# A change to a kernel

A Trainium2 kernel in Tile for eight cores. Each change is traced through the code before it is run; then its result is given, and at the end why.

## The inputs

From the reference program:

~~~python
D_MODEL = 2048
BATCH = 1
SEQ = 256
DEPTH = 1
DA_HEADS = 8
DA_HEAD_DIM = 64
DA_V_DIM = 2 * DA_HEAD_DIM
NSA_HEADS = 16
NSA_KV_GROUPS = 4
NSA_HEADS_PER_GROUP = NSA_HEADS // NSA_KV_GROUPS
NSA_HEAD_DIM = 64
CMP_BLOCK = 32
CMP_STRIDE = 16
CMP_HIDDEN = 256
SLC_BLOCK = 64
SLC_TOPK = 16
N_LOCAL_BLOCKS = 2
WINDOW = 512
Q_BLOCK = 128
REL_BUCKETS = 32
REL_MAX_DIST = 128
REL_HEADS = DA_HEADS + NSA_HEADS
PEER_HEADS = 8
PEER_NKEYS = 128
PEER_EXPERTS = PEER_NKEYS * PEER_NKEYS
PEER_KEY_DIM = 128
PEER_TOPK = 16
PEER_CHUNK = 128
DN_ALPHA = (2 * DEPTH) ** 0.25
DN_BETA = (8 * DEPTH) ** -0.25
LN_EPS = 1e-5
NEG = -1e30
FORCE_SCORE = 1e4
DA_QK_W = DA_HEADS * 2 * DA_HEAD_DIM
DA_V_W = DA_HEADS * DA_V_DIM
NSA_Q_W = NSA_HEADS * NSA_HEAD_DIM
NSA_KV_W = NSA_KV_GROUPS * NSA_HEAD_DIM
NSA_GATE_W = 3 * NSA_HEADS
IN_SIZES = (DA_QK_W, DA_QK_W, DA_V_W, NSA_Q_W, NSA_KV_W, NSA_KV_W, NSA_KV_W, NSA_KV_W, NSA_KV_W, NSA_KV_W, NSA_GATE_W, D_MODEL, D_MODEL)
~~~

The reference program's inputs, by name, type and shape, before any split over the cores:

~~~text
x: bfloat16 [1, 256, 2048]
w_in: bfloat16 [1, 2048, 9776]
da_lam_q: bfloat16 [1, 2, 64]
da_lam_k: bfloat16 [1, 2, 64]
da_subln_g: bfloat16 [1, 128]
cmp_pe_k: bfloat16 [1, 32, 64]
cmp_w1_k: bfloat16 [1, 2048, 256]
cmp_w2_k: bfloat16 [1, 256, 64]
cmp_pe_v: bfloat16 [1, 32, 64]
cmp_w1_v: bfloat16 [1, 2048, 256]
cmp_w2_v: bfloat16 [1, 256, 64]
w_branch_da: bfloat16 [1, 1024, 2048]
w_branch_nsa: bfloat16 [1, 1024, 2048]
w_out: bfloat16 [1, 2048, 2048]
ln1_g: bfloat16 [1, 2048]
ln1_b: bfloat16 [1, 2048]
peer_wq: bfloat16 [1, 2048, 1024]
peer_subkey1: bfloat16 [1, 128, 64]
peer_subkey2: bfloat16 [1, 128, 64]
peer_u: bfloat16 [1, 16384, 2048]
peer_v: bfloat16 [1, 16384, 2048]
ln2_g: bfloat16 [1, 2048]
ln2_b: bfloat16 [1, 2048]
rel_bias: bfloat16 [32, 24]
~~~

## The kernel

This version passes the check below. Parts that the changes do not touch are left out, as marked.

~~~python
import numpy as np
import concourse.bass as bass
from concourse import mybir
BF = mybir.dt.bfloat16
F32 = mybir.dt.float32
U32 = mybir.dt.uint32
AF = mybir.ActivationFunctionType
ALU = mybir.AluOpType
AX = mybir.AxisListType
GROUPS = [list(range(8))]
AXES = ("core_a", "core_b", "hbm")
ALPHA = 2.0 ** 0.25
NEG = -1e30
EPS = 1e-5
GC = 2.0 * 0.7978845608028654
def input_shard_spec():
    return {
        "peer_u": (None, AXES, None),
        "peer_v": (None, AXES, None),
        "w_branch_da": (None, None, AXES),
        "w_branch_nsa": (None, None, AXES),
        "w_out": (None, None, AXES),
        "peer_wq": (None, None, AXES),
    }
def _buckets():
    dist = np.arange(256)
    n = dist.astype(np.float32)
    nf = np.maximum(n, np.float32(1))
    large = 16 + (
        np.log(nf / np.float32(16)) / np.float32(np.log(8.0)) * np.float32(16)
    ).astype(np.int32)
    large = np.minimum(large, 31)
    return np.where(dist < 16, dist, large)
def _consts():
    bf = mybir.dt.np(BF)
    c = np.zeros((128, 768), np.float32)
    c[:, 0:128] = np.eye(128)
# ... lines 38 to 41 left out
    for qt in range(2):
# ... lines 43 to 52 left out
    for j in range(383):
        d = 255 - j
        if d >= 0:
            m[bk[d], j] = 1.0
        else:
            m[32, j] = 1.0
    return c.astype(bf), m.astype(bf)
def kernel(tc, ins, outs):
    nc = tc.nc
    V, S, P, T, Q = nc.vector, nc.scalar, nc.gpsimd, nc.tensor, nc.sync
    pid = nc.partition_id()
    pidh = pid // 2
    cst_np, m_np = _consts()
    cst_d = nc.inline_tensor(cst_np, name="cst_tab")
    m_d = nc.inline_tensor(m_np, name="bkt_tab")
    w_in = ins["w_in"][0]
    with tc.sbuf_pool(name="keep", bufs=1) as kp, tc.sbuf_pool(name="ring", bufs=1) as rg:
        NA, NU = 10, 16
        def col(w, c0, n):
            return w[:, bass.ds(c0, n)].rearrange("(k p) c -> p k c", p=128)
        def slot(shape):
            return rg.tile(shape, BF, name="ra", bufs=NA)
        def big(shape):
            return rg.tile(shape, BF, name="big", bufs=5)
        cst = kp.tile([128, 768], BF, name="cst")
        ident = cst[:, 0:128]
        anti = cst[:, 128:256]
        iota = cst[:, 256:384]
        bk = kp.tile([33, 384], BF, name="bk")
        tab = kp.tile([33, 3], BF, name="tab")
        V.memset(tab[32:33, :], NEG)
        xT = big([128, 16, 256])
        V.memset(xT[:, 0, 0:2], 0.0)
        oT = kp.tile([128, 2, 256], BF, name="oT")
        sg = kp.tile([128, 4, 256], BF, name="sg")
        ones = kp.tile([128, 1], BF, name="ones")
        V.memset(ones[:], 1.0)
        avg8 = kp.tile([8, 128], F32, name="avg8")
        V.memset(avg8[:], 1.0 / 2048.0)
        idf = kp.tile([128, 128], F32, name="idf")
        epst = kp.tile([128, 1], F32, name="epst")
        V.memset(epst[:], EPS)
        one = kp.tile([128, 1], F32, name="one")
        V.memset(one[:], 1.0)
        psum = tc.psum_pool(name="psf", bufs=1)
        pq = psum.__enter__()
        class PS:
            NB = {"acc": 2, "log": 2, "wtp": 1, "tp": 1, "ut": 2}
            def tile(self, shape, dt, name):
                return pq.tile(shape, dt, name=name, bufs=self.NB[name])
        pp = PS()
        front = tc.sbuf_pool(name="front", bufs=1)
        fp = front.__enter__()
        S.preload_act_table_set("natural_log_exp_and_others")
        ET = mybir.EngineType
        xn = [slot([128, 2048]) for _ in range(2)]
        lqk = fp.tile([128, 2, 2, 64], BF, name="lqk")
        subg = fp.tile([128, 1], BF, name="subg")
        pen = fp.tile([32, 2, 64], BF, name="pen")
        ldm = tc.manual_schedule(engines={ET.Pool, ET.SP})
        ldm.__enter__()
        warm = kp.tile([128, 512], BF, name="warm")
        V.memset(warm[:], 0.0)
        tabf = fp.tile([32, 24], BF, name="tabf")
        Q.dma_start(out=tabf[:], in_=ins["rel_bias"][:, :])
        S.dma_start(out=bk[:], in_=m_d[:, :])
        S.dma_start(out=xn[1][:], in_=ins["x"][0][128:256, :])
        Q.dma_start(out=cst[:], in_=cst_d[:, :])
        Q.dma_start(out=xn[0][:], in_=ins["x"][0][0:128, :])
        pv = nc.vector.partition_id()
        V.tensor_copy(tab[0:32, 0:1], tabf[:, bass.ds(pv, 1)])
        V.tensor_copy(tab[0:32, 1:3], tabf[:, bass.ds(pv * 2 + 8, 2)])
        bps = pp.tile([3, 384], F32, name="acc")
        T.matmul(bps[:], lhsT=tab[:], rhs=bk[:], start=True, stop=True)
        bsb = fp.tile([3, 384], BF, name="bsb")
        V.tensor_copy(bsb[:], bps[:])
        def keep_warm(ps, n):
            for _ in range(n):
                T.matmul(ps, lhsT=warm[:, 0:ps.shape[0]], rhs=warm[:, 0:ps.shape[1]], start=True, stop=True)
        wps = pp.tile([128, 512], F32, name="acc")
        keep_warm(wps[:], 8)
        vecd = nc.dram_tensor("biasvec", [3, 384], BF, kind="Internal")
        Q.dma_start(out=vecd[:, :], in_=bsb[:])
        V.tensor_copy(idf[:], ident)
        trev = fp.tile([128, 3, 256], BF, name="trev")
        P.dma_start(out=pen[:, 0, :], in_=ins["cmp_pe_k"][0])
        P.dma_start(out=pen[:, 1, :], in_=ins["cmp_pe_v"][0])
        def col_load(out, c0, n):
            Q.dma_start(out=out, in_=col(w_in, c0, n))
        def wl(parts):
            t = slot([128, 16, 128])
            o = 0
            for c0, n in parts:
                col_load(t[:, :, o:o + n], c0, n)
                o += n
            return t
        def kvoff(kind):
            return pidh * 64 + (4096 + 256 * kind)
        w1 = []
        def w1_load():
            l8 = len(w1)
            t = slot([128, 8, 256])
            for i, nm in enumerate(("cmp_w1_k", "cmp_w1_v")):
                Q.dma_start(out=t[64 * i:64 * i + 64],
                            in_=ins[nm][0][l8 * 512:l8 * 512 + 512, :].rearrange("(l d) c -> d l c", d=64))
            w1.append(t)
        wqn = wl([(pid * 128 + 3072, 128)])
        Q.dma_start(out=trev[:], in_=bass.AP(vecd, 0, [[1, 128], [384, 3], [1, 256]]))
        wkk = wl([(kvoff(2), 64), (kvoff(4), 64)])
        wgs = fp.tile([128, 16, 6], BF, name="wgs")
        col_load(wgs[:], pid * 6 + 5632, 6)
        wkv = wl([(kvoff(0), 64), (kvoff(1), 64)])
        wqd = wl([(pid * 128, 128)])
        w1_load()
        w1_load()
        w1_load()
        w1_load()
        wkd = wl([(pid * 128 + 1024, 128)])
        wmg = [[], []]
        wb = [None, None]
        def wmg_load(b):
            for hk in range(2):
                t = slot([128, 8, 256])
                Q.dma_start(out=t[:], in_=w_in[hk * 1024:hk * 1024 + 1024, bass.ds(pid * 256 + (5680 + 2048 * b), 256)]
                            .rearrange("(k p) c -> p k c", p=128))
                wmg[b].append(t)
        wmg_load(1)
        wv = big([128, 16, 256])
        col_load(wv[:, :, 128:192], kvoff(3), 64)
        col_load(wv[:, :, 192:256], kvoff(5), 64)
        col_load(wv[:, :, 0:128], pid * 128 + 2048, 128)
        wmg_load(0)
        for b in (1, 0):
            nm = ("w_branch_da", "w_branch_nsa")[b]
            wb[b] = kp.tile([128, 8, 256], BF, name=nm + "_s")
            Q.dma_start(out=wb[b][:], in_=ins[nm][0].rearrange("(k p) c -> p k c", p=128))
        uns = []
        bulk = []
        def bulk_load(out, in_, after=None):
            h = out.shape[1] // 2
            for s in (slice(0, h), slice(h, 2 * h)):
                ld = Q.dma_start(out=out[:, s], in_=in_[:, s])
                if after is not None:
                    tc.add_manual_dep(ld.ins, after.ins.name, mybir.DependencyInfo(
                        mybir.DependencyClass.Sync, mybir.DependencyReason.DATA), reason="background load")
                    after = None
                if len(bulk) >= 3:
                    tc.add_manual_dep(ld.ins, bulk[-3].ins.name, mybir.DependencyInfo(
                        mybir.DependencyClass.Sync, mybir.DependencyReason.DATA), reason="background load")
                bulk.append(ld)
        def uload(n):
            for _ in range(n):
                e = len(uns)
                un = slot([128, 2048])
                bulk_load(un[:], ins["peer_u"][0][e * 128:(e + 1) * 128, :])
                uns.append(un)
        uload(3)
        wo = kp.tile([128, 16, 256], BF, name="wo")
        for hk in range(2):
            bulk_load(wo[:, hk * 8:hk * 8 + 8, :],
                      ins["w_out"][0][hk * 1024:hk * 1024 + 1024, :].rearrange("(k p) c -> p k c", p=128))
        wq = kp.tile([128, 16, 128], BF, name="wq")
        uload(2)
        bulk_load(wq[:], ins["peer_wq"][0].rearrange("(k p) c -> p k c", p=128))
        uload(5)
        w2k = fp.tile([128, 2, 64], BF, name="w2k")
        P.dma_start(out=w2k[:], in_=ins["cmp_w2_k"][0].rearrange("(k p) d -> p k d", p=128))
        w2v = fp.tile([128, 2, 64], BF, name="w2v")
        P.dma_start(out=w2v[:], in_=ins["cmp_w2_v"][0].rearrange("(k p) d -> p k d", p=128))
        P.dma_start(out=lqk[:, 0], in_=ins["da_lam_q"][0:1].to_broadcast([128, 2, 64]))
        P.dma_start(out=lqk[:, 1], in_=ins["da_lam_k"][0:1].to_broadcast([128, 2, 64]))
        P.dma_start(out=subg[:], in_=ins["da_subln_g"][0].rearrange("(p a) -> p a", a=1))
        sk = kp.tile([128, 2, 64], BF, name="sk")
        P.dma_start(out=sk[:, 0, :], in_=ins["peer_subkey1"][0])
        P.dma_start(out=sk[:, 1, :], in_=ins["peer_subkey2"][0])
        lno = kp.tile([128, 2, 2], BF, name="lno")
        P.dma_start(out=lno[:, 0, :], in_=ins["ln1_g"][0][bass.ds(pid * 256, 256)].rearrange("(k p) -> p k", p=128))
        P.dma_start(out=lno[:, 1, :], in_=ins["ln1_b"][0][bass.ds(pid * 256, 256)].rearrange("(k p) -> p k", p=128))
        ln2 = kp.tile([128, 2, 256], BF, name="ln2")
        for i, nm in enumerate(("ln2_g", "ln2_b")):
            P.dma_start(out=ln2[:, i, :], in_=ins[nm][0].rearrange("(q o c) -> q o c", q=8, o=1).to_broadcast([8, 16, 256]))
        subgf = fp.tile([128, 1], F32, name="subgf")
        P.tensor_copy(out=subgf[:], in_=subg[:])
# ... lines 236 to 238 left out
        for tt in range(2):
            for g in range(2):
                tp = pp.tile([128, 8, 128], BF, name="log")
                for k in range(8):
                    kk_ = g * 8 + k
                    T.transpose(tp[:, k, :], xn[tt][:, kk_ * 128:(kk_ + 1) * 128], ident)
                if g == 0:
                    V.tensor_copy(xT[:, g * 8:g * 8 + 8, tt * 128:(tt + 1) * 128], tp[:])
                else:
                    S.copy(xT[:, g * 8:g * 8 + 8, tt * 128:(tt + 1) * 128], tp[:])
        def projT(lhs, w=0, tag="acc"):
            ps = pp.tile([128, 256], F32, name=tag)
            keep_warm(ps[:], w)
            for k in range(16):
                T.matmul(ps[:], lhsT=lhs(k), rhs=xT[:, k, :], start=(k == 0), stop=(k == 15))
            return ps
        def diag(scal, nm):
            d = fp.tile([128, 128], BF, name=nm)
            V.tensor_scalar(out=d[:], in0=ident, scalar1=scal, scalar2=None, op0=ALU.mult)
            return d
        def softmax(ls, nm):
            mxn = fp.tile([128, 2], F32, name="mx" + nm)
            pr = fp.tile([128, 2, 256], BF, name="pr" + nm)
            sm = fp.tile([128, 2], F32, name="sm" + nm)
            for m in range(2):
                nk = ls[m].shape[-1]
                V.tensor_reduce(out=mxn[:, m:m + 1], in_=ls[m], axis=AX.X, op=ALU.max, negate=True)
                S.activation(out=pr[:, m, 0:nk], in_=ls[m], func=AF.Exp,
                             bias=mxn[:, m:m + 1], accum_out=sm[:, m:m + 1])
            return pr, sm
        def logits(nk, qs, q, k, m, tr, tag, w=0):
            lm = pp.tile([128, 256], F32, name=tag)
            keep_warm(lm[:], w)
            T.matmul(lm[:, 0:nk], lhsT=q[64 * m:64 * m + 64, qs], rhs=k[64 * m:64 * m + 64, 0:nk],
                     start=True, stop=False)
            T.matmul(lm[:, 0:nk], lhsT=anti, rhs=trev[:, tr, 256 - nk:256], start=False, stop=True)
            return lm[:, 0:nk]
        def qsl(qt):
            return slice(qt * 128, qt * 128 + 128)
        nlam = fp.tile([128, 1], F32, name="nlam")
        qd = fp.tile([128, 256], BF, name="qd")
        kd = fp.tile([128, 256], BF, name="kd")
        qnf = fp.tile([128, 256], F32, name="qnf")
        qn = fp.tile([128, 256], BF, name="qn")
        qsw = fp.tile([128, 256], BF, name="qsw")
        kk = fp.tile([128, 256], BF, name="kk")
        vn = fp.tile([128, 2, 256], BF, name="vn")
        gsg = fp.tile([128, 2, 6], F32, name="gsg")
        kB = fp.tile([128, 272], BF, name="kB")
        kA = fp.tile([128, 256], BF, name="kA")
        def proj_v(c0, tts=(0, 1)):
            for tt in tts:
                ps = pp.tile([128, 512], F32, name="log" if c0 else "acc")
                ps = ps[:, 0:128]
                for k in range(16):
                    T.matmul(ps, lhsT=xT[:, k, tt * 128:(tt + 1) * 128], rhs=wv[:, k, c0:c0 + 128],
                             start=(k == 0), stop=(k == 15))
                if tt == 0 and c0 == 0:
                    V.tensor_copy(vn[:, tt, c0:c0 + 128], ps)
                else:
                    S.copy(vn[:, tt, c0:c0 + 128], ps)
        def lam():
            lpr = fp.tile([128, 2, 64], F32, name="lpr")
            V.tensor_tensor(out=lpr[:], in0=lqk[:, 0], in1=lqk[:, 1], op=ALU.mult)
            lsm = fp.tile([128, 2], F32, name="lsm")
            V.tensor_reduce(out=lsm[:], in_=lpr[:], axis=AX.X, op=ALU.add)
            S.activation(out=lsm[:], in_=lsm[:], func=AF.Exp)
            V.tensor_tensor(out=nlam[:], in0=lsm[:, 1:2], in1=lsm[:, 0:1], op=ALU.subtract)
            V.tensor_scalar(out=nlam[:], in0=nlam[:], scalar1=-0.2, scalar2=None, op0=ALU.add)
        def da(qt):
            nkb = qt + 1
            nk = 128 * nkb
            qs = qsl(qt)
            pr, rs = softmax([logits(nk, qs, qd, kd, m, 0, ("log", "acc")[qt]) for m in range(2)], f"d{qt}")
            yield
            V.reciprocal(rs[:], rs[:])
            w2_ = fp.tile([128, 1], F32, name=f"w2_{qt}")
            V.tensor_tensor(out=w2_[:], in0=rs[:, 1:2], in1=nlam[:], op=ALU.mult)
            d0 = diag(rs[:, 0:1], f"d0{qt}")
            d1 = diag(w2_[:], f"d1{qt}")
            yield
            wt_ps = pp.tile([128, 2, 128], F32, name="wtp")
            for kb in range(nkb):
                T.matmul(wt_ps[:, kb, :], lhsT=pr[:, 0, kb * 128:kb * 128 + 128], rhs=d0[:], start=True, stop=False)
                T.matmul(wt_ps[:, kb, :], lhsT=pr[:, 1, kb * 128:kb * 128 + 128], rhs=d1[:], start=False, stop=True)
            wt = fp.tile([128, 2, 128], BF, name=f"wt{qt}")
            V.tensor_copy(wt[:, 0:nkb, :], wt_ps[:, 0:nkb, :])
            yield
            o_ps = pp.tile([128, 128], F32, name=("tp", "acc")[qt])
            for kb in range(nkb):
                T.matmul(o_ps[:], lhsT=wt[:, kb, :], rhs=vn[:, kb, 0:128], start=(kb == 0), stop=(kb == nkb - 1))
            junk = fp.tile([128, 128], BF, name="junk")
            ssq = fp.tile([128, 1], F32, name=f"ssq{qt}")
            S.activation(out=junk[:], in_=o_ps[:], func=AF.Square, accum_out=ssq[:])
            S.activation(out=ssq[:], in_=ssq[:], func=AF.Ln, scale=1.0 / 128.0, bias=epst[:])
            S.activation(out=ssq[:], in_=ssq[:], func=AF.Exp, scale=-0.5)
            on = fp.tile([128, 128], BF, name=f"on{qt}")
            V.tensor_scalar(out=on[:], in0=o_ps[:], scalar1=ssq[:], scalar2=0.8, op0=ALU.mult, op1=ALU.mult)
            yield
            ot_ps = pp.tile([128, 128], BF, name=("wtp", "tp")[qt])
            T.transpose(ot_ps[:], on[:], ident)
            V.tensor_scalar(out=oT[:, 0, qs], in0=ot_ps[:], scalar1=subgf[:], scalar2=None, op0=ALU.mult)
            yield
        cm = {}
        def cmp():
            hp = fp.tile([16, 2, 256], F32, name="hp")
            pss = [pp.tile([16, 256], F32, name="ut") for _ in range(2)]
            for l in range(32):
                src = kA if l < 16 else kB
                for i in range(2):
                    T.matmul(pss[i][:], lhsT=src[64 * i:64 * i + 64, l:l + 241:16],
# ... lines 350 to 352 left out
            V.tensor_copy(hp[:, 0, :], pss[0][:])
            S.copy(hp[:, 1, :], pss[1][:])
            yield
            hpw = pp.tile([128, 512], F32, name="tp")
# ... lines 357 to 362 left out
            hx = fp.tile([128, 4, 15], F32, name="hx")
            V.tensor_copy(hx[:], hps[:, :, 0:15])
            hu = fp.tile([128, 4, 15], F32, name="hu")
            V.tensor_tensor(out=hu[:], in0=hx[:], in1=hx[:], op=ALU.mult)
            V.tensor_scalar(out=hu[:], in0=hu[:], scalar1=0.044715, scalar2=1.0, op0=ALU.mult, op1=ALU.add)
            V.tensor_tensor(out=hu[:], in0=hu[:], in1=hx[:], op=ALU.mult)
            V.tensor_scalar(out=hu[:], in0=hu[:], scalar1=-50.0, scalar2=None, op0=ALU.max)
            S.activation(out=hu[:], in_=hu[:], func=AF.Exp, scale=-GC)
# ... lines 371 to 373 left out
            hTk = fp.tile([128, 2, 15], F32, name="hTk")
            V.tensor_tensor(out=hTk[:], in0=hu[:, 0:2], in1=hx[:, 0:2], op=ALU.mult)
            hTv = fp.tile([128, 2, 15], BF, name="hTv")
            V.tensor_tensor(out=hTv[:], in0=hu[:, 2:4], in1=hx[:, 2:4], op=ALU.mult)
            yield
            kps = pp.tile([128, 16], F32, name="tp")
# ... lines 380 to 382 left out
            kcc = fp.tile([128, 16], F32, name="kcc")
            V.tensor_copy(kcc[:, 0:15], kps[:, 0:15])
            vps = pp.tile([15, 64], F32, name="wtp")
            for j in range(2):
                T.matmul(vps[:], lhsT=hTv[:, j, :], rhs=w2v[:, j, :], start=(j == 0), stop=(j == 1))
            vcc = fp.tile([15, 64], BF, name="vcc")
            S.copy(vcc[:], vps[:])
            cm["k"], cm["v"] = kcc, vcc
            yield
            lcps = [pp.tile([128, 2, 16], F32, name=nm) for nm in ("wtp", "tp")]
            for qt in range(2):
                for i in range(2):
                    T.matmul(lcps[i][:, qt, 0:15], lhsT=qnf[64 * i:64 * i + 64, qsl(qt)],
                             rhs=kcc[64 * i:64 * i + 64, 0:15], start=True, stop=True)
            lcs = fp.tile([128, 2, 2, 15], F32, name="lcs")
# ... lines 398 to 400 left out
            cmx = fp.tile([128, 4], F32, name="cmx")
            lv = lcs[:].rearrange("p a b c -> p (a b) c")
            V.tensor_reduce(out=cmx[:], in_=lv, axis=AX.X, op=ALU.max)
            V.tensor_tensor(out=lv, in0=lv, in1=cmx[:].unsqueeze(2).to_broadcast([128, 4, 15]), op=ALU.subtract)
            S.activation(out=lv, in_=lv, func=AF.Exp)
            yield
            pcb = fp.tile([128, 4, 16], BF, name="pcb")
            for qt in range(2):
                V.tensor_tensor(out=pcb[:, 2 * qt:2 * qt + 2, 0:15], in0=lcs[:, qt],
                                in1=cst[:, 416 + 16 * qt:416 + 16 * qt + 15].unsqueeze(1).to_broadcast([128, 2, 15]),
                                op=ALU.mult)
            csm = fp.tile([128, 4], F32, name="csm")
            V.tensor_reduce(out=csm[:], in_=pcb[:, :, 0:15], axis=AX.X, op=ALU.add)
            V.tensor_scalar(out=csm[:], in0=csm[:], scalar1=1e-30, scalar2=None, op0=ALU.max)
            V.reciprocal(csm[:], csm[:])
            V.tensor_tensor(out=csm[:].rearrange("p (a b) -> p a b", a=2), in0=csm[:].rearrange("p (a b) -> p a b", a=2),
                            in1=gsg[:, :, 0::3], op=ALU.mult)
            dcs = [diag(csm[:, g:g + 1], f"dc{g}") for g in range(4)]
            yield
            cps = pp.tile([16, 4, 128], F32, name="wtp")
            for g in range(4):
                T.matmul(cps[0:15, g, :], lhsT=pcb[:, g, 0:15], rhs=dcs[g][:], start=True, stop=True)
            pct = fp.tile([16, 4, 128], BF, name="pct")
            S.copy(pct[0:15], cps[0:15])
            cm["p"] = pct
            yield
        pts = [fp.tile([128, 2, 2, 2, 128], BF, name=f"pt{qt}") for qt in range(2)]
        def nsa(qt, i):
            nkb = qt + 1
            nk = 128 * nkb
            pr, rs = softmax([logits(nk, qsl(qt), qn if b == i else qsw, kk, b, 1 + i, ("log", "acc")[i], 4 - 4 * min(qt + i + b, 1)) for b in range(2)], f"n{i}{qt}")
            yield
            V.reciprocal(rs[:], rs[:])
            V.tensor_tensor(out=rs[:], in0=rs[:], in1=gsg[:, qt, 3 * i + 1:3 * i + 3], op=ALU.mult)
            dbs = [diag(rs[:, b:b + 1], f"db{i}{b}") for b in range(2)]
            yield
            p_ps = pp.tile([128, 2, 2, 128], F32, name="wtp" if i == 0 else "tp")
            for b in range(2):
                for kb in range(nkb):
                    T.matmul(p_ps[:, b, kb, :], lhsT=pr[:, b, kb * 128:kb * 128 + 128], rhs=dbs[b][:],
                             start=True, stop=True)
            if i == 0:
                V.tensor_copy(pts[qt][:, i, :, 0:nkb, :], p_ps[:, :, 0:nkb, :])
            else:
                S.copy(pts[qt][:, i, :, 0:nkb, :], p_ps[:, :, 0:nkb, :])
            yield
        def nsa_out(qt):
            nkb = qt + 1
            on_ps = pp.tile([128, 128], F32, name="ut")
            for i in range(2):
                oo = on_ps[64 * i:64 * i + 64, :]
                for b in range(2):
                    for kb in range(nkb):
                        T.matmul(oo, lhsT=vn[:, kb, 128 + 64 * b:192 + 64 * b], rhs=pts[qt][:, i, b, kb, :],
                                 start=(b == 0 and kb == 0), stop=False)
                T.matmul(oo, lhsT=cm["v"][:], rhs=cm["p"][0:15, 2 * qt + i, :], start=False, stop=True)
            if qt == 0:
                V.tensor_copy(oT[:, 1, qsl(qt)], on_ps[:])
            else:
                S.copy(oT[:, 1, qsl(qt)], on_ps[:])
        gps = {}
        def gate_mm(b, jt, q):
            if q == 0:
                gps[b, jt] = pp.tile([128, 256], F32, name="log" if b == jt else "ut")
            for k in range(4 * q, 4 * q + 4):
                T.matmul(gps[b, jt][:], lhsT=wmg[b][k // 8][:, k % 8, jt * 128:jt * 128 + 128], rhs=xT[:, k, :],
                         start=(k == 0), stop=(k == 15))
        sges = {}
        def gate_cl(b, jt):
            sges[b, jt] = fp.tile([128, 256], F32, name="sge", bufs=4)
            V.tensor_scalar(out=sges[b, jt][:], in0=gps[b, jt][:], scalar1=-80.0, scalar2=None, op0=ALU.max)
        def gate_ev(b, jt):
            sge = sges[b, jt]
            S.activation(out=sge[:], in_=sge[:], func=AF.Exp, scale=-1.0)
            S.activation(out=sge[:], in_=sge[:], func=AF.Ln, bias=one[:])
            S.activation(out=sg[:, b * 2 + jt, :], in_=sge[:], func=AF.Exp, scale=-1.0)
        def allgather(dst, src, repeat, **kw):
            with tc.collective(replica_groups=GROUPS, shared_outs=[dst], sems=1) as cc:
                (sem,) = cc.sems
                inc = cc.remote_dma_broadcast_einops(dst, src, remote_sem=sem, repeat=repeat, **kw)
                cc.wait_inc(sem, inc, acquire=[dst])
        def alltoall(dst, src, rearrange, **kw):
            with tc.collective(replica_groups=GROUPS, shared_outs=[dst], sems=1) as cc:
                (sem,) = cc.sems
                inc = cc.remote_dma_broadcast_einops(dst, src, remote_sem=sem, rearrange=rearrange, **kw)
                cc.wait_inc(sem, inc, acquire=[dst])
        sel16 = fp.tile([16, 16], F32, name="sel16")
        V.tensor_copy(sel16[:], cst[0:16, 464:480])
        w2kf = fp.tile([128, 2, 2, 64], F32, name="w2kf")
        P.tensor_copy(out=w2kf[:, :, 0, :], in_=w2k[:])
        P.tensor_copy(out=w2kf[:, :, 1, :], in_=w2k[:])
        da0, da1, cg = da(0), da(1), cmp()
        n = [[nsa(qt, i) for i in range(2)] for qt in range(2)]
        oall = big([128, 2, 8, 256])
        ps = projT(lambda k: wqn[:, k, :])
        S.activation(out=qn[:], in_=ps[:], func=AF.Copy, scale=0.125)
        V.tensor_scalar(out=qnf[:], in0=ps[:], scalar1=0.125, scalar2=None, op0=ALU.mult)
        ps = pp.tile([128, 256], F32, name="acc")
        keep_warm(ps[:], 4)
        T.matmul(ps[:], lhsT=cst[:, 512:640], rhs=qn[:], start=True, stop=True)
        V.tensor_copy(qsw[:], ps[:])
        pps = pp.tile([128, 32], BF, name="tp")
        T.transpose(pps[:], pen[:].rearrange("p a d -> p (a d)"), ident[0:32, 0:32])
        V.tensor_copy(kA[:, 240:256], pps[:, 0:16])
        V.tensor_copy(kB[:, 256:272], pps[:, 16:32])
        ps = projT(lambda k: wkk[:, k, :], 9)
        S.copy(kk[:], ps[:])
        next(n[0][0])
        ps = pp.tile([128, 2, 8], F32, name="acc")
        for tt in range(2):
            for k in range(16):
                T.matmul(ps[:, tt, 0:6], lhsT=xT[:, k, tt * 128:(tt + 1) * 128], rhs=wgs[:, k, :],
                         start=(k == 0), stop=(k == 15))
        V.tensor_scalar(out=gsg[:], in0=ps[:, :, 0:6], scalar1=-80.0, scalar2=None, op0=ALU.max)
        S.activation(out=gsg[:], in_=gsg[:], func=AF.Exp, scale=-1.0)
        V.tensor_scalar(out=gsg[:], in0=gsg[:], scalar1=1.0, scalar2=None, op0=ALU.add)
        V.reciprocal(gsg[:], gsg[:])
        next(n[0][1])
        next(n[0][0])
        ps = projT(lambda k: wkv[:, k, :], 0, "ut")
        V.tensor_copy(kB[:, 0:256], ps[:])
        S.copy(kA[:, 0:240], ps[:, 0:240])
        next(n[0][0])
        next(n[0][1])
        next(n[1][0])
        next(n[0][1])
        next(n[1][1])
        next(n[1][0])
        ps = projT(lambda k: wqd[:, k, :], 0, "ut")
        V.tensor_scalar(out=qd[:], in0=ps[:], scalar1=0.125, scalar2=None, op0=ALU.mult)
        next(n[1][0])
        next(n[1][1])
        next(cg)
        lam()
        next(n[1][1])
        next(cg)
        next(cg)
        next(cg)
        next(cg)
        next(cg)
        ps = projT(lambda k: wkd[:, k, :])
        S.copy(kd[:], ps[:])
        next(cg)
        gate_mm(1, 0, 0)
        next(da0)
        next(cg)
        next(da1)
        next(da0)
        gate_mm(1, 0, 1)
        next(cg)
        gate_mm(1, 0, 2)
        gate_mm(1, 0, 3)
        next(da0)
        gate_cl(1, 0)
        next(da1)
        proj_v(128)
        next(cg)
        gate_mm(1, 1, 0)
        gate_mm(1, 1, 1)
        next(da1)
        proj_v(0, (0,))
        next(cg)
        proj_v(0, (1,))
        next(da0)
        next(da1)
# ... lines 566 to 585 left out
        bps2 = [pp.tile([128, 2, 256], F32, name="acc") for _ in range(2)]
        def branch(jt, b):
            for c in range(8):
                T.matmul(bps2[jt][:, b, :], lhsT=wb[b][:, c, jt * 128:jt * 128 + 128], rhs=oall[:, b, c, :],
                         start=(c == 0), stop=(c == 7))
        for q in range(4):
# ... lines 592 to 596 left out
        front.__exit__(None, None, None)
        mid = tc.sbuf_pool(name="mid", bufs=1, reuse_waits="tile")
        mp = mid.__enter__()
        uload(6)
        def f2():
            return mp.tile([128, 2, 256], F32, name="f2", bufs=4)
        uTs = []
        def ut(n, both=True, names=("ut",)):
            for _ in range(n):
                e, g = len(uTs) // 2, len(uTs) % 2
                if g == 0:
                    uT = rg.tile([128, 16, 128], BF, name="uT", bufs=NU)
                else:
                    uT = uTs[-1]
                tp = pp.tile([128, 8, 128], BF, name=names[len(uTs) % len(names)])
                for k in range(8):
                    T.transpose(tp[:, k, :], uns[e][:, (g * 8 + k) * 128:(g * 8 + k + 1) * 128], ident)
                if both and g == 0:
                    V.tensor_copy(uT[:, 0:8, :], tp[:])
                else:
                    S.copy(uT[:, g * 8:g * 8 + 8, :], tp[:])
                uTs.append(uT)
        mx = mp.tile([128, 2, 256], BF, name="mx")
        mall = big([128, 8, 2, 256])
        t0 = mp.tile([128, 2, 256], F32, name="t0")
        for jt in range(2):
            V.tensor_tensor(out=t0[:, jt, :], in0=bps2[jt][:, 1, :], in1=sg[:, 2 + jt, :], op=ALU.mult)
        for jt in range(2):
            branch(jt, 0)
            t1 = mp.tile([128, 256], F32, name="t1")
            V.tensor_tensor(out=t1[:], in0=bps2[jt][:, 0, :], in1=sg[:, jt, :], op=ALU.mult)
            V.tensor_tensor(out=mx[:, jt, :], in0=t0[:, jt, :], in1=t1[:], op=ALU.add)
        with tc.collective(replica_groups=GROUPS, shared_outs=[mall[:]], sems=2) as cc:
# ... lines 630 to 633 left out
        lnof = kp.tile([128, 2, 2], F32, name="lnof")
        V.tensor_copy(lnof[:], lno[:])
        xo = f2()
        V.tensor_scalar(out=xo[:], in0=xT[:, bass.ds(pv * 2, 2), :], scalar1=ALPHA, scalar2=None, op0=ALU.mult)
        ut(8, names=("ut", "log"))
        zz = mp.tile([128, 2, 2, 256], BF, name="zz")
        zf = f2()
        zps = [pp.tile([128, 256], F32, name="acc") for _ in range(2)]
        sps = pp.tile([1, 512], F32, name="tp")
# ... lines 643 to 647 left out
        for jt in range(2):
# ... lines 649 to 651 left out
        ut(2, names=("ut", "log"))
        for jt in range(2):
            T.matmul(sps[:], lhsT=ones[:], rhs=zz[:, jt].rearrange("p a t -> p (a t)"), start=(jt == 0), stop=(jt == 1))
        st = mp.tile([1, 512], F32, name="st")
        V.tensor_copy(st[:], sps[:])
        sall = mp.tile([8, 512], F32, name="sall")
        allgather(sall[:], st[:], "R p f -> S (R p) f")
        ut(2, names=("ut", "log"))
        bps = pp.tile([128, 2, 256], F32, name="acc")
        keep_warm(bps[:].rearrange("p a t -> p (a t)"), 4)
        T.matmul(bps[:].rearrange("p a t -> p (a t)"), lhsT=avg8[:], rhs=sall[:], start=True, stop=True)
        var = mp.tile([128, 256], F32, name="var")
        S.activation(out=var[:], in_=bps[:, 0, :], func=AF.Square)
        V.tensor_tensor(out=var[:], in0=bps[:, 1, :], in1=var[:], op=ALU.subtract)
        S.activation(out=var[:], in_=var[:], func=AF.Ln, bias=epst[:])
        S.activation(out=var[:], in_=var[:], func=AF.Exp, scale=-0.5)
        V.tensor_tensor(out=zf[:], in0=zf[:], in1=bps[:, 0:1, :].to_broadcast([128, 2, 256]), op=ALU.subtract)
        hb = mp.tile([128, 2, 256], BF, name="hb")
# ... lines 670 to 679 left out
        skp = pp.tile([128, 128], BF, name="tp")
        T.transpose(skp[:], sk[:].rearrange("p a d -> p (a d)"), ident)
        skT = mp.tile([128, 128], BF, name="skT")
        V.tensor_copy(skT[:], skp[:])
        ut(4, names=("ut", "log"))
        ut(2, names=("wtp", "acc"))
        ut(6, names=("ut", "log"))
        ga = big([128, 16, 256])
        aps = {}
        def um(e, k0=0, k1=16):
            if e % 2 == 0 and k0 == 0:
                aps[e // 2] = pp.tile([128, 2, 256], F32, name=("log", "log", "wtp", "ut", "ut")[e // 2 % 5])
            ps = aps[e // 2]
            for k in range(k0, k1):
                T.matmul(ps[:, e % 2, :], lhsT=uTs[2 * e][:, k, :], rhs=hT[:, k, :], start=(k == 0), stop=(k == 15))
        def gelu(p):
            S.activation(out=ga[:, 2 * p:2 * p + 2, :], in_=aps[p][:], func=AF.Gelu_apprx_tanh)
        qps = pp.tile([128, 256], F32, name="acc")
        for k in range(16):
            T.matmul(qps[:], lhsT=wq[:, k, :], rhs=hT[:, k, :], start=(k == 0), stop=(k == 15))
        qh = mp.tile([128, 256], BF, name="qh")
        qhc = V.tensor_copy(qh[:], qps[:])
        um(0, 0, 5)
        sc = mp.tile([128, 4, 128], F32, name="f2", bufs=4)
        for hf in range(2):
            scp = pp.tile([128, 2, 128], F32, name="acc")
# ... lines 706 to 710 left out
        sc2 = mp.tile([128, 4, 128], F32, name="f2", bufs=4)
        tv = mp.tile([128, 4, 16], F32, name="tv")
        ti = mp.tile([128, 4, 16], U32, name="ti")
        def top16(jobs):
            for vals, vals2, ov, oi in jobs:
                V.max(out=ov[:, 0:8], in_=vals)
            for vals, vals2, ov, oi in jobs:
                V.match_replace(out=vals2, in_to_replace=ov[:, 0:8], in_values=vals, imm_value=-3e38)
            for vals, vals2, ov, oi in jobs:
                V.max(out=ov[:, 8:16], in_=vals2)
            for vals, vals2, ov, oi in jobs:
                V.max_index(out=oi[:, 0:8], in_max=ov[:, 0:8], in_values=vals)
            for vals, vals2, ov, oi in jobs:
                V.max_index(out=oi[:, 8:16], in_max=ov[:, 8:16], in_values=vals2)
# ... lines 725 to 727 left out
        for tt in range(2):
# ... lines 729 to 731 left out
        cv = mp.tile([128, 2, 16], F32, name="cv")
        ci = mp.tile([128, 2, 16], U32, name="ci")
        top16([(cand[:, tt, :], cand2[:, tt, :], cv[:, tt, :], ci[:, tt, :]) for tt in range(2)])
        ncm = mp.tile([128, 2], F32, name="ncm")
        V.tensor_scalar(out=ncm[:], in0=cv[:, :, 0], scalar1=-1.0, scalar2=None, op0=ALU.mult)
        tif = mp.tile([128, 4, 16], F32, name="tif")
        V.tensor_copy(tif[:], ti[:])
        cab = mp.tile([128, 2, 2, 16], U32, name="cab")
        V.tensor_scalar(out=cab[:, 0], in0=ci[:], scalar1=4, scalar2=None, op0=ALU.logical_shift_right)
        V.tensor_scalar(out=cab[:, 1], in0=ci[:], scalar1=15, scalar2=None, op0=ALU.bitwise_and)
        cabf = mp.tile([128, 2, 2, 16], F32, name="cabf")
        V.tensor_copy(cabf[:], cab[:])
        it16 = cst[:, 448:464]
        rt = mp.tile([128, 2, 3, 16], BF, name="rt")
        for hf in range(2):
            eq = mp.tile([128, 2, 16, 16], F32, name="f2", bufs=4)
# ... lines 748 to 764 left out
        ge = mp.tile([128, 2, 16], F32, name="ge")
        gs = mp.tile([128, 2], F32, name="gs")
        for tt in range(2):
# ... lines 768 to 770 left out
        V.tensor_tensor(out=rt[:, :, 2, :], in0=ge[:], in1=gs[:].unsqueeze(2).to_broadcast([128, 2, 16]), op=ALU.mult)
# ... lines 772 to 775 left out
        rtT = mp.tile([48, 8, 2, 16], BF, name="rtT")
        rps = pp.tile([48, 2, 128], BF, name="tp")
        for tt in range(2):
            T.transpose(rps[:, tt, :], rt[:, tt].rearrange("p c k -> p (c k)"), ident)
        V.tensor_copy(rtT[:].rearrange("p s a t -> p a s t"), rps[:].rearrange("p a (s t) -> p a s t", s=8))
        rD = mp.tile([128, 3, 32], BF, name="rD")
# ... lines 782 to 785 left out
        rf = mp.tile([128, 3, 32], F32, name="rf")
# ... lines 787 to 789 left out
        def gbuild(q4):
            a, q2 = q4 // 4, q4 % 4
            gp = pp.tile([128, 4, 128], F32, name="acc")
            for j in range(4):
                t = q4 * 4 + j
                oa = mp.tile([128, 128], BF, name="oa", bufs=6)
                ob = mp.tile([128, 128], BF, name="ob", bufs=6)
# ... lines 797 to 804 left out
        def gmul(a):
            for e4 in range(4):
                o = ga[:, 4 * e4:4 * e4 + 4, 128 * a:128 * a + 128].rearrange("p e (r t) -> p e r t", r=8)
                V.tensor_tensor(out=o, in0=o, in1=Grbuf[:, a, :, 4 * e4:4 * e4 + 4, :].rearrange("p r e t -> p e r t"),
                                op=ALU.mult)
# ... lines 810 to 817 left out
        blk = mp.tile([128, 128], F32, name="blk")
# ... lines 819 to 821 left out
        for e in range(16):
            vt = slot([128, 2048]) if e < NA else rg.tile([128, 2048], BF, name="uT", bufs=NU)
            bulk_load(vt[:], ins["peer_v"][0][e * 128:(e + 1) * 128, :],
                      qhc if e == 0 else None)
            vts.append(vt)
        pbc = tc.psum_pool(name="psb", bufs=1, reuse_waits="tile")
        pb = pbc.__enter__()
        def expert_out(tt, e0, e1, cs=(0, 1, 2, 3)):
            for e in range(e0, e1):
                for c in cs:
                    T.matmul(yps[tt][c][:], lhsT=ga[:, e, tt * 128:tt * 128 + 128],
                             rhs=vts[e][:, c * 512:(c + 1) * 512], start=(e == 0), stop=(e == 15))
        yo = [mp.tile([128, 256], BF, name=f"yo{tt}") for tt in range(2)]
        ybs = [rg.tile([128, 2048], BF, name="uT", bufs=NU) for _ in range(2)]
        def evac(tt, cs):
            for c in cs:
                if c % 2 == 0:
                    V.tensor_copy(ybs[tt][:, c * 512:(c + 1) * 512], yps[tt][c][:])
                elif c == 3 and len(cs) == 1:
                    V.tensor_copy(ybs[tt][:, 1536:1792], yps[tt][3][:, 0:256])
                    S.copy(ybs[tt][:, 1792:2048], yps[tt][3][:, 256:512])
                else:
                    S.copy(ybs[tt][:, c * 512:(c + 1) * 512], yps[tt][c][:])
        def reduce(tt, parts):
            yb = ybs[tt]
            with tc.collective(replica_groups=GROUPS, shared_outs=[yo[tt][parts[0][0] * 32:parts[-1][-1] * 32 + 32, :]],
# ... lines 848 to 850 left out
                for n_, cs in enumerate(parts):
                    src = yb[:, cs[0] * 512:cs[-1] * 512 + 512]
                    dst = yo[tt][cs[0] * 32:cs[-1] * 32 + 32, :]
                    inc = cc.remote_dma_broadcast_einops(dst, src, remote_sem=cc.sems[n_],
                                                         reduce="R (S t) (q c) -> S (q t) c", op=ALU.add,
                                                         sizes={"q": 2 * len(cs), "S": 8})
                    waits.append((cc.sems[n_], inc, dst, src))
                for s_, inc, dst, src in waits:
                    cc.wait_inc(s_, inc, acquire=[dst], acquire_for_writing=[src])
        def norm(tt):
            y = mp.tile([128, 256], F32, name=f"y{tt}")
            sts = mp.tile([128, 2], F32, name=f"sts{tt}")
            jk = mp.tile([128, 256], BF, name="jk")
# ... lines 864 to 866 left out
            mps = pb.tile([128, 2], F32, name=f"y{tt}0")
            T.matmul(mps[:], lhsT=blk[:], rhs=sts[:], start=True, stop=True)
            mm = mp.tile([128, 2], F32, name=f"mm{tt}")
            V.tensor_copy(mm[:], mps[:])
            vr = mp.tile([128, 1], F32, name=f"vr{tt}")
# ... lines 872 to 877 left out
            yf = mp.tile([128, 256], BF, name=f"yf{tt}")
            V.scalar_tensor_tensor(out=yf[:], in0=y[:], scalar=vr[:], in1=ln2[:, 1, :], op0=ALU.mult, op1=ALU.add)
            yall = [rg.tile([128, 1024], BF, name="uT", bufs=NU) for _ in range(2)]
# ... lines 881 to 888 left out
        yps = [[pb.tile([128, 512], F32, name=f"y0{c}") for c in range(4)]]
        expert_out(0, 0, 6)
        hres = f2()
        hq = mp.tile([128, 16, 2, 48], BF, name="hq")
        P.memset(hq[:], 0.0)
        hps2 = pb.tile([128, 2, 256], F32, name="y10")
        V.tensor_copy(hq[:, :, :, 16:32],
                      hT[:].rearrange("p k (a t) -> p k a t", a=2)[:, :, :, bass.ds(pv * 16, 16)])
        for tt in range(2):
# ... lines 898 to 904 left out
        S.activation(out=hres[:], in_=hps2[:], func=AF.Copy, scale=ALPHA)
        expert_out(0, 6, 16)
        yps.append([pb.tile([128, 512], F32, name=f"y1{c}") for c in range(4)])
# ... lines 908 to 923 left out
~~~

## The check

Each version is built for the chip and then run in the instruction-level simulator with its race detector on. The run must end, and the outputs must be finite and agree with the reference within bounds. A version can fail by a data race, a semaphore race, a deadlock, NaN or inf, wrong values, a read of memory that it has not written, or a refusal by the build. The simulator fills memory that was never written with NaN and refuses most reads of bytes that still belong to an earlier tile. Tile gives a tile its slot at its first write; tiles of one tag take their slots in the order in which the code first writes them, while other ready work may be reordered; a deadlock over slots is found when the kernel is built.

## Change 1, to the kernel above

~~~diff
--- before.py
+++ after.py
@@ -73,7 +73,7 @@
         def slot(shape):
             return rg.tile(shape, BF, name="ra", bufs=NA)
         def big(shape):
-            return rg.tile(shape, BF, name="big", bufs=5)
+            return rg.tile(shape, BF, name="big", bufs=4)
         cst = kp.tile([128, 768], BF, name="cst")
         ident = cst[:, 0:128]
         anti = cst[:, 128:256]
@@ -137,57 +137,58 @@
         trev = fp.tile([128, 3, 256], BF, name="trev")
         P.dma_start(out=pen[:, 0, :], in_=ins["cmp_pe_k"][0])
         P.dma_start(out=pen[:, 1, :], in_=ins["cmp_pe_v"][0])
-        def col_load(out, c0, n):
-            Q.dma_start(out=out, in_=col(w_in, c0, n))
-        def wl(parts):
+        bulk = []
+        def hold(ld, n):
+            if len(bulk) >= n:
+                tc.add_manual_dep(ld.ins, bulk[-n].ins.name, mybir.DependencyInfo(
+                    mybir.DependencyClass.Sync, mybir.DependencyReason.DATA), reason="background load")
+            bulk.append(ld)
+        def rows(hk, c0, n):
+            return w_in[hk * 1024:hk * 1024 + 1024, bass.ds(c0, n)].rearrange("(k p) c -> p k c", p=128)
+        def wl(c0, n=3):
             t = slot([128, 16, 128])
-            o = 0
-            for c0, n in parts:
-                col_load(t[:, :, o:o + n], c0, n)
-                o += n
+            for hk in range(2):
+                ld = Q.dma_start(out=t[:, hk * 8:hk * 8 + 8, :], in_=rows(hk, c0, 128))
+                if n:
+                    hold(ld, n)
             return t
-        def kvoff(kind):
-            return pidh * 64 + (4096 + 256 * kind)
+        def wl256(c0, n=3):
+            ts = []
+            for hk in range(2):
+                ts.append(slot([128, 8, 256]))
+                ld = Q.dma_start(out=ts[hk][:], in_=rows(hk, c0, 256))
+                if n:
+                    hold(ld, n)
+            return ts
         w1 = []
         def w1_load():
             l8 = len(w1)
             t = slot([128, 8, 256])
             for i, nm in enumerate(("cmp_w1_k", "cmp_w1_v")):
-                Q.dma_start(out=t[64 * i:64 * i + 64],
-                            in_=ins[nm][0][l8 * 512:l8 * 512 + 512, :].rearrange("(l d) c -> d l c", d=64))
+                hold(Q.dma_start(out=t[64 * i:64 * i + 64],
+                                 in_=ins[nm][0][l8 * 512:l8 * 512 + 512, :].rearrange("(l d) c -> d l c", d=64)), 4)
             w1.append(t)
-        wqn = wl([(pid * 128 + 3072, 128)])
+        wkn = wl256(pid * 256 + 4096, 0)
+        wqn = wl(pid * 128 + 3072, 0)
         Q.dma_start(out=trev[:], in_=bass.AP(vecd, 0, [[1, 128], [384, 3], [1, 256]]))
-        wkk = wl([(kvoff(2), 64), (kvoff(4), 64)])
         wgs = fp.tile([128, 16, 6], BF, name="wgs")
-        col_load(wgs[:], pid * 6 + 5632, 6)
-        wkv = wl([(kvoff(0), 64), (kvoff(1), 64)])
-        wqd = wl([(pid * 128, 128)])
+        hold(Q.dma_start(out=wgs[:], in_=col(w_in, pid * 6 + 5632, 6)), 4)
         w1_load()
         w1_load()
         w1_load()
         w1_load()
-        wkd = wl([(pid * 128 + 1024, 128)])
-        wmg = [[], []]
+        wqd = wl(pid * 128)
+        wkd = wl(pid * 128 + 1024)
+        wmg = [None, None]
         wb = [None, None]
-        def wmg_load(b):
-            for hk in range(2):
-                t = slot([128, 8, 256])
-                Q.dma_start(out=t[:], in_=w_in[hk * 1024:hk * 1024 + 1024, bass.ds(pid * 256 + (5680 + 2048 * b), 256)]
-                            .rearrange("(k p) c -> p k c", p=128))
-                wmg[b].append(t)
-        wmg_load(1)
-        wv = big([128, 16, 256])
-        col_load(wv[:, :, 128:192], kvoff(3), 64)
-        col_load(wv[:, :, 192:256], kvoff(5), 64)
-        col_load(wv[:, :, 0:128], pid * 128 + 2048, 128)
-        wmg_load(0)
+        wmg[1] = wl256(pid * 256 + 7728)
+        wv = wl(pid * 128 + 2048)
+        wmg[0] = wl256(pid * 256 + 5680)
         for b in (1, 0):
             nm = ("w_branch_da", "w_branch_nsa")[b]
             wb[b] = kp.tile([128, 8, 256], BF, name=nm + "_s")
-            Q.dma_start(out=wb[b][:], in_=ins[nm][0].rearrange("(k p) c -> p k c", p=128))
+            hold(Q.dma_start(out=wb[b][:], in_=ins[nm][0].rearrange("(k p) c -> p k c", p=128)), 3)
         uns = []
-        bulk = []
         def bulk_load(out, in_, after=None):
             h = out.shape[1] // 2
             for s in (slice(0, h), slice(h, 2 * h)):
@@ -281,7 +282,8 @@
         qnf = fp.tile([128, 256], F32, name="qnf")
         qn = fp.tile([128, 256], BF, name="qn")
         qsw = fp.tile([128, 256], BF, name="qsw")
-        kk = fp.tile([128, 256], BF, name="kk")
+        recv = fp.tile([64, 8, 256], BF, name="recv")
+        send = slot([64, 8, 256])
         vn = fp.tile([128, 2, 256], BF, name="vn")
         gsg = fp.tile([128, 2, 6], F32, name="gsg")
         kB = fp.tile([128, 272], BF, name="kB")
@@ -428,7 +430,7 @@
         def nsa(qt, i):
             nkb = qt + 1
             nk = 128 * nkb
-            pr, rs = softmax([logits(nk, qsl(qt), qn if b == i else qsw, kk, b, 1 + i, ("log", "acc")[i], 4 - 4 * min(qt + i + b, 1)) for b in range(2)], f"n{i}{qt}")
+            pr, rs = softmax([logits(nk, qsl(qt), qn if i == 0 else qsw, recv[:, 2 + 2 * b, :], 0, 1 + i, ("log", "acc")[i]) for b in range(2)], f"n{i}{qt}")
             yield
             V.reciprocal(rs[:], rs[:])
             V.tensor_tensor(out=rs[:], in0=rs[:], in1=gsg[:, qt, 3 * i + 1:3 * i + 3], op=ALU.mult)
@@ -492,7 +494,23 @@
         da0, da1, cg = da(0), da(1), cmp()
         n = [[nsa(qt, i) for i in range(2)] for qt in range(2)]
         oall = big([128, 2, 8, 256])
-        ps = projT(lambda k: wqn[:, k, :])
+        kvp = [pp.tile([128, 256], F32, name="acc") for _ in range(2)]
+        for hk in range(2):
+            for jt in range(2):
+                for k in range(8):
+                    T.matmul(kvp[jt][:], lhsT=wkn[hk][:, k, jt * 128:jt * 128 + 128], rhs=xT[:, hk * 8 + k, :],
+                             start=(hk == 0 and k == 0), stop=(hk == 1 and k == 7))
+        for jt in range(2):
+            for h in range(2):
+                g = 2 * jt + h
+                o = send[:, 2 * g:2 * g + 2, :]
+                s = kvp[jt][64 * h:64 * h + 64, :].unsqueeze(1).to_broadcast([64, 2, 256])
+                if h == 0:
+                    V.tensor_copy(o, s)
+                else:
+                    S.copy(o, s)
+        alltoall(recv[:], send[:], "R d S t -> S d R t")
+        ps = projT(lambda k: wqn[:, k, :], 0, "log")
         S.activation(out=qn[:], in_=ps[:], func=AF.Copy, scale=0.125)
         V.tensor_scalar(out=qnf[:], in0=ps[:], scalar1=0.125, scalar2=None, op0=ALU.mult)
         ps = pp.tile([128, 256], F32, name="acc")
@@ -503,9 +521,9 @@
         T.transpose(pps[:], pen[:].rearrange("p a d -> p (a d)"), ident[0:32, 0:32])
         V.tensor_copy(kA[:, 240:256], pps[:, 0:16])
         V.tensor_copy(kB[:, 256:272], pps[:, 16:32])
-        ps = projT(lambda k: wkk[:, k, :], 9)
-        S.copy(kk[:], ps[:])
-        next(n[0][0])
+        for i in range(2):
+            P.tensor_copy(out=kA[64 * i:64 * i + 64, 0:240], in_=recv[:, i, 0:240])
+            P.tensor_copy(out=kB[64 * i:64 * i + 64, 0:256], in_=recv[:, i, :])
         ps = pp.tile([128, 2, 8], F32, name="acc")
         for tt in range(2):
             for k in range(16):
@@ -515,19 +533,19 @@
         S.activation(out=gsg[:], in_=gsg[:], func=AF.Exp, scale=-1.0)
         V.tensor_scalar(out=gsg[:], in0=gsg[:], scalar1=1.0, scalar2=None, op0=ALU.add)
         V.reciprocal(gsg[:], gsg[:])
+        wps = pp.tile([128, 512], F32, name="acc")
+        keep_warm(wps[:], 8)
+        next(n[0][0])
         next(n[0][1])
         next(n[0][0])
-        ps = projT(lambda k: wkv[:, k, :], 0, "ut")
-        V.tensor_copy(kB[:, 0:256], ps[:])
-        S.copy(kA[:, 0:240], ps[:, 0:240])
+        next(cg)
         next(n[0][0])
         next(n[0][1])
         next(n[1][0])
         next(n[0][1])
         next(n[1][1])
         next(n[1][0])
-        ps = projT(lambda k: wqd[:, k, :], 0, "ut")
-        V.tensor_scalar(out=qd[:], in0=ps[:], scalar1=0.125, scalar2=None, op0=ALU.mult)
+        next(cg)
         next(n[1][0])
         next(n[1][1])
         next(cg)
@@ -535,8 +553,13 @@
         next(n[1][1])
         next(cg)
         next(cg)
-        next(cg)
-        next(cg)
+        vps = pp.tile([128, 2, 2, 64], BF, name="acc")
+        for tt in range(2):
+            for b in range(2):
+                T.transpose(vps[:, tt, b, :], recv[:, 3 + 2 * b, tt * 128:tt * 128 + 128], ident[0:64, 0:64])
+        V.tensor_copy(vn[:, :, 128:256], vps[:].rearrange("p a b d -> p a (b d)"))
+        ps = projT(lambda k: wqd[:, k, :])
+        V.tensor_scalar(out=qd[:], in0=ps[:], scalar1=0.125, scalar2=None, op0=ALU.mult)
         next(cg)
         ps = projT(lambda k: wkd[:, k, :])
         S.copy(kd[:], ps[:])
@@ -553,7 +576,6 @@
         next(da0)
         gate_cl(1, 0)
         next(da1)
-        proj_v(128)
         next(cg)
         gate_mm(1, 1, 0)
         gate_mm(1, 1, 1)
~~~

### Trace

1. Hunks in order.
   - `big` goes from 5 to 4 slots of 8192 bytes per partition.
   - The loads are rewritten. `hold` adds Sync deps through `bulk`. `wl`, `wl256`, `wkn`, `wqn`, `w1`, `wqd`, `wkd`, `wmg` and `wv` all take tag `ra` (`NA` = 10, 4096 bytes each); `wv` leaves `big`, and `wkk` and `wkv` go.
   - `kk` is replaced by `recv` ([64,8,256], `front`) and `send = slot([64, 8, 256])` (tag `ra`).
   - `nsa` logits read `recv[:, 2 + 2 * b, :]` with m = 0.
   - `kvp` (two `acc` tiles), the copies into `send`, and an `alltoall` into `recv` are added.
   - Pool copies fill `kA` and `kB` from `recv`.
   - `next(cg)` calls move, a `wps` warm-up is added, and `vps` transposes fill `vn[:, :, 128:256]`. `wqd` moves later and `proj_v(128)` goes.

2. `big`. The printed users were `xT`, `wv`, `oall`, `mall`, `ga`; `wv` is gone, so one tile and one slot leave together. Other users may sit in left-out lines and are not guessed at. Space: −8192 for `big`, +4096 for `recv`, −512 for `kk`, so the total falls.

3. Columns of `wkn`. `pid * 256 + 4096` with width 256: core 0 takes 4096–4351 (kind 0), core 5 takes 5376–5631 (kind 5), core 7 takes 5888–6143. The sum of `IN_SIZES` is 4096 + 1536 + 48 + 4096 = 9776, so cores 6 and 7 stay in bounds and send finite columns that nobody uses. `rows(hk, ...)` takes 1024 rows per half, matching `xT[:, hk * 8 + k, :]`.

4. Routing. Are the groups sent to the right cores? Column half `h` of `jt` is group g = 2·jt + h, and it goes to `send[:, 2g:2g+2]`, destinations 2g and 2g+1. The old `kvoff` used `pidh` = pid // 2, which is the same group. With "R d S t -> S d R t", `recv[:, R]` holds kind R. The old `kk` held kinds 2 and 4, now `2 + 2 * b`; the old `wv` held 3 and 5, now `3 + 2 * b`; `kA`/`kB` held 0 and 1, now `recv[:, i]`. All agree.

5. Query side. With m = 0, `logits` reads rows 0–63 of q. Head 0 sits there in `qn`; head 1 does in `qsw`, the half-swapped copy that the old expression used for b = 0, i = 1. `recv[:, 2 + 2 * b, :]` has 64 partitions starting at 0, matching. This closes.

6. Operands. `kvp` is 1 KiB per partition and each tile owns a bank, so the interleaved groups do not clear each other's bits. ScalarE and VectorE may read PSUM with a zero-step middle dim, and `send` is SBUF. Pool reads `recv` and writes `kA`, both SBUF, so the GpSimd ban on PSUM is not met. For i = 1 it writes partitions 64–127 from 0–63; the Trainium skill does not give a refusal for different start partitions there. `vps` is a BF transpose of [64,128] with `ident[0:64, 0:64]`, output [128,64], 512 bytes in total, even runs on 4-byte starts, so the pairing rule is met.

7. `hold`. Each dep points at `bulk[-n]`, an earlier DMA in code order (n = 3 or 4), and `bulk_load` continues the same list. These edges only run backwards, so they form no cycle alone. They do tie each later load to earlier ones.

8. Generator counts. `cg` was advanced six times before `wkd`. Now: one after `next(n[0][0])`, one in place of the `wqd` block, one before `lam()`, two after it, and one after `qd`: six. `kcc` and `pct` keep their order. `cmp` reads `kA` and `kB` after the Pool copies in code order.

9. Tag `ra`, who takes slots in which order? A slot comes at the first write, in the code's write order. Writes: `xn[1]`, `xn[0]` (1–2), `wkn` two (3–4), `wqn` (5), `w1` four (6–9), `wqd` (10), `wkd` (11), `wmg[1]` (12–13), `wv` (14), `wmg[0]` (15–16), then `uload(3)`, `uload(2)`, `uload(5)`: ten `un` tiles (17–26). The first write of `send` is `V.tensor_copy(o, s)` in the `kvp` block, far below all the loads. `send` is tile 27.

10. Can tile 27 get a slot? With ten slots, tile 27 needs 17 of the 26 earlier tiles released, and all of them first written. The last ten are `uns[0]`–`uns[9]`. Therefore tiles 1–16 must all be free, plus one `un`.

11. Which of tiles 1–16 free without `send`? `xn` frees after the transposes into `xT`, `wkn` after the `kvp` matmuls, `wqn` after its `projT`. That is five, letting tiles 11–15 in. `wqd`, `wkd`, `wmg` and `wv` are read only with `xT`, so reordering might free those as well.

12. `w1` (tiles 6–9) is read in `cmp` alongside `src[64 * i:64 * i + 64, l:l+241:16]`, where src is `kA` or `kB` (the rhs lines are partly left out, but no other use for `w1` is printed). Their columns 0–239 and 0–255 come from `P.tensor_copy(... in_=recv[:, i, ...])`, and `recv` comes from `alltoall(recv[:], send[:], ...)`, which needs `send` written.

13. The cycle: the write of `send` waits for its slot; that slot comes after the `un` tiles have theirs and one `un` is released; the `un` tiles need the four `w1` slots; `w1` is released by `cmp`; `cmp` reads `kA`; `kA` waits on `recv`; `recv` waits on `send`. Freeing an `un` also takes `ut`, which stands after `front.__exit__`. Could allocation at the `tile()` call escape it? `slot([64, 8, 256])` is called below `uload(5)` too, so the place would still be 27.

14. Did the former code have this? There, the printed `ra` tiles up to `uload(5)` were all DMA loads whose releases depended only on earlier ones; no compute-written tile queued behind the `un` tiles. So the loop is new with `send`.

15. Weighing: routing, shapes, banks and yield counts close. Step 13 holds on every schedule, since no reordering changes the order within a tag, and it is found while the slots are assigned. The forecast is a deadlock over the `ra` slots at build time, ahead of any value being compared.

Verdict before the run: it deadlocks (chance of passing: 4 in 100).

### Result

The version deadlocked.

~~~text
concourse.bass_interp.DeadlockException: Deadlock detected!
Tile acc_392 (needed by I-393, InstMatmult from kernel.py::131) is waiting for a slot of tag 'acc' (without tag= or offset=, a tile's tag is its name) of pool 'psf' (bufs=2); all of that tag's slots are held by acc_330, acc_331.
Tile ra_205 (needed by I-206, InstDMACopy from kernel.py::159) is waiting for a slot of tag 'ra' (without tag= or offset=, a tile's tag is its name) of pool 'ring' (bufs=10); all of that tag's slots are held by ra_178, ra_181, ra_184, ra_187, ra_190, ra_193, ra_196, ra_198, ra_200, ra_203.
If the tiles on a line above must be live at the same time, raise bufs= for their tag or give some of them another tag.
Core 0, ins I-208, InstDMACopy from kernel.py::190 deadlocked waiting for instruction I-206, InstDMACopy from kernel.py::159 to start in instruction I-208
Core 0, ins I-210, InstDMACopy from kernel.py::190 deadlocked waiting for instruction I-208, InstDMACopy from kernel.py::190 to start in instruction I-210
Core 0, ins I-212, InstDMACopy from kernel.py::195 deadlocked waiting for instruction I-206, InstDMACopy from kernel.py::159 to complete in instruction I-212
Core 0, ins I-212, InstDMACopy from kernel.py::195 deadlocked waiting for instruction I-210, InstDMACopy from kernel.py::190 to start in instruction I-212
Core 0, ins I-213, InstDMACopy from kernel.py::195 deadlocked waiting for instruction I-208, InstDMACopy from kernel.py::190 to complete in instruction I-213
Core 0, ins I-213, InstDMACopy from kernel.py::195 deadlocked waiting for instruction I-206, InstDMACopy from kernel.py::159 to start in instruction I-213
Core 0, ins I-213, InstDMACopy from kernel.py::195 deadlocked waiting for instruction I-212, InstDMACopy from kernel.py::195 to start in instruction I-213
Core 0, ins I-215, InstDMACopy from kernel.py::195 deadlocked waiting for instruction I-213, InstDMACopy from kernel.py::195 to start in instruction I-215
[cut]
~~~

## Trying a fix

Step 13 found this cycle. The ten `ra` holders, ra_178 to ra_203, are `w1` four times, `wqd`, `wkd`, `wmg[1]` twice, `wv` and the first half of `wmg[0]`; ra_205 is its second half. acc_330 and acc_331 are `kvp`, held for `send`. `send` needs a tag of its own.

~~~diff
--- before.py
+++ after.py
@@ -284,5 +284,5 @@
         qsw = fp.tile([128, 256], BF, name="qsw")
         recv = fp.tile([64, 8, 256], BF, name="recv")
-        send = slot([64, 8, 256])
+        send = kp.tile([64, 8, 256], BF, name="send")
         vn = fp.tile([128, 2, 256], BF, name="vn")
         gsg = fp.tile([128, 2, 6], F32, name="gsg")
~~~

`send` then needs no `ra` slot, so `kvp` drains, `recv` fills, `cmp` runs and the `w1` tiles free slots for the loads. In `keep` no later tile takes its bytes. Per partition the front total changes by −8192 + 4096 − 512 + 4096 = −512, and after `front` by −4096. What the deadlock may have hidden is the Pool copies across partitions, the new collective, or an unprinted user of `big`; these leave moderate doubt. Chance of passing: 77 in 100.

The patched version passed the check.

The run confirms the cure: with `send` out of `ra`, the version builds and agrees with the reference; the patched version was not run on a chip. No extra order is added and the change stays whole. What it gives up is 4096 bytes per partition of `keep` to the end of the kernel, where an `ra` slot would be reused. `fp.tile`, beside `recv`, is another place, which was not run. The Pool copies, the collective and `big` at 4 slots passed together and were not tested alone.

## Why change 1 failed

Tiles of one tag are first written in code order, which is the check's stated rule, so a tile written by compute stands behind every earlier load of its tag, and each of those must find a slot without it. Before the change the printed `ra` tiles up to `uload(5)` were all loads, and what their readers needed came at most from earlier tiles of the tag: `cmp` reads `w1` with `kA` and `kB`, which came from `wkv`, a load that stood before `w1`.

The trace's cycle has a second arm, through `acc`. Only the copies into `send` release the two `kvp` tiles. The next `acc` tile, for `keep_warm(ps[:], 4)`, therefore waits, and the `projT` calls that would release `wqd` and `wkd` take `acc` behind it. So `send` waits on `ra`, `ra` on `acc`, and `acc` on `send`. Five releases (two `xn`, two `wkn`, `wqn`) let tiles 11 to 15 in, and the stall comes at tile 16, before any `un` tile.

In `keep` the tile has a slot of its own, which opens both arms.

On a chip. The build stops while the instructions are being ordered, so no program exists and nothing reaches a chip.

The trace in hindsight. Steps 9 and 13 decided it: `send` is tile 27 and its write depends on slots that need it. The counts (16 + 10, five released, tiles 11 to 15 let in) hold.

Step 10's "Therefore tiles 1–16 must all be free" does not follow: any 17 of the 26 would do, so by count alone `w1` could stay held if five `un` tiles were released. Step 13 leans on this where it says that the `un` tiles need the four `w1` slots. The cycle stands all the same, because the printed `ut` calls that begin on an `un` tile take PSUM tiles behind those of `cmp`, which waits on `recv`.

Step 11's "reordering might free those as well" is not borne out: the message still shows those tiles held, `wqd` and `wkd` because their `projT` calls need an `acc` slot behind `kvp`. The trace missed that `acc` loop.

Step 12 rested on left-out lines for the use of `w1`; the ten holders fit it. The passing run of the patched version bears out routing, `vps`, the Pool copies with different start partitions and the `cg` counts, in the simulator only.

To carry over. When a compute-written tile joins a tag shared with prefetched loads, count its place by first write, not by use, and check that, without it, every earlier tile of the tag can get a slot and enough of them can be released to leave one for it, including through the PSUM tags that its producer holds.
